# A change to a kernel

A Trainium2 kernel in Tile for eight cores. Each change is traced through the code before it is run; then its result is given, and at the end why.

## The inputs

From the reference program:

~~~python
D_MODEL = 1024
BATCH = 1
SEQ = 512
DEPTH = 2
N_MEM = 256
N_MIXERS = 2
N_GLA = (DEPTH + 1) // 2
N_CONV = DEPTH // 2
GLA_HEADS = 4
GLA_DK = 128
GLA_DV = 256
GLA_QK = GLA_HEADS * GLA_DK
GLA_V = GLA_HEADS * GLA_DV
GLA_GATE_RANK = 16
GLA_GATE_NORM = 16.0
GLA_CHUNK = 64
CONV_CH = D_MODEL
CONV_WIDTH = 31
MEM_HEADS = 4
MEM_DH = 128
MEM_W = MEM_HEADS * MEM_DH
D_FF = 2816
ALPHA = (2 * DEPTH) ** 0.25
BETA = (8 * DEPTH) ** -0.25
LN_EPS = 1e-5
RMS_EPS = 1e-6
GLA_IN = 2 * GLA_QK + 2 * GLA_V + GLA_GATE_RANK + MEM_W
GLA_OUT_IN = GLA_V + MEM_W
CONV_IN = 2 * CONV_CH + MEM_W
CONV_OUT_IN = CONV_CH + MEM_W
kernel_name = "hybrid_gla_conformer_deepnorm_memory"
_drawn_inputs = setup_float32
def setup_float32(seed: int = 0) -> dict:
    key = jax.random.key(0)
    ks = jax.random.split(key, 20)
    nrm = lambda k, shape, s: jax.random.normal(k, shape, jnp.float32) * s
    return {
        "x": nrm(ks[0], (BATCH, SEQ, D_MODEL), 1.0),
        "mem": nrm(ks[1], (BATCH, N_MEM, D_MODEL), 1.0),
        "ln_g": 1.0 + nrm(ks[2], (DEPTH, 3, D_MODEL), 0.01),
        "ln_b": nrm(ks[3], (DEPTH, 3, D_MODEL), 0.01),
        "ffn1_w_gu": nrm(ks[4], (DEPTH, D_MODEL, 2 * D_FF), D_MODEL ** -0.5),
        "ffn1_w_down": nrm(ks[5], (DEPTH, D_FF, D_MODEL), BETA * D_FF ** -0.5),
        "ffn2_w_gu": nrm(ks[6], (DEPTH, D_MODEL, 2 * D_FF), D_MODEL ** -0.5),
        "ffn2_w_down": nrm(ks[7], (DEPTH, D_FF, D_MODEL), BETA * D_FF ** -0.5),
        "mem_w_kv": nrm(ks[8], (DEPTH, D_MODEL, 2 * MEM_W), D_MODEL ** -0.5),
        "gla_w_in": nrm(ks[9], (N_GLA, D_MODEL, GLA_IN), D_MODEL ** -0.5),
        "gla_w_gate2": nrm(ks[10], (N_GLA, GLA_GATE_RANK, GLA_QK), GLA_GATE_RANK ** -0.5),
        "gla_b_gate": nrm(ks[11], (N_GLA, GLA_QK), 0.01),
        "gla_g_onorm": 1.0 + nrm(ks[12], (N_GLA, GLA_DV), 0.01),
        "gla_w_out": nrm(ks[13], (N_GLA, GLA_OUT_IN, D_MODEL), BETA * GLA_OUT_IN ** -0.5),
        "conv_w_in": nrm(ks[14], (N_CONV, D_MODEL, CONV_IN), D_MODEL ** -0.5),
        "conv_w_dw": nrm(ks[15], (N_CONV, CONV_WIDTH, CONV_CH), CONV_WIDTH ** -0.5),
        "conv_b_dw": nrm(ks[16], (N_CONV, CONV_CH), 0.01),
        "conv_ln_g": 1.0 + nrm(ks[17], (N_CONV, CONV_CH), 0.01),
        "conv_ln_b": nrm(ks[18], (N_CONV, CONV_CH), 0.01),
        "conv_w_out": nrm(ks[19], (N_CONV, CONV_OUT_IN, D_MODEL), BETA * CONV_OUT_IN ** -0.5),
    }
def setup_float32(seed=0):
    import zlib
    import numpy as np
    out = dict(_drawn_inputs(seed))
    spreads = {}
    factors = {'gla_w_gate2': 3.108,
     'gla_b_gate': 24.252,
     'gla_g_onorm': 55.629,
     'conv_b_dw': 8.0,
     'conv_ln_g': 53.668,
     'conv_ln_b': 54.165,
     'mem': 3.328,
     'mem_w_kv': 3.24}
    for name, (base, spread) in spreads.items():
        noise = np.random.default_rng([zlib.crc32(name.encode()), seed]).standard_normal(out[name].shape)
        drawn = base * np.exp(spread * noise) if base else spread * noise
        out[name] = __import__('jax').numpy.asarray(drawn.astype(out[name].dtype))
    for name, factor in factors.items():
        out[name] = (out[name] * factor).astype(out[name].dtype)
    return out
def setup_inputs():
    return {k: jnp.asarray(v).astype(jnp.bfloat16) for k, v in setup_float32(0).items()}
~~~

## The kernel

This version passes the check below. Parts that the changes do not touch are left out, as marked.

~~~python
from concourse import mybir
import concourse.bass as bass
BF = mybir.dt.bfloat16
F32 = mybir.dt.float32
I32 = mybir.dt.int32
ALU = mybir.AluOpType
ACT = mybir.ActivationFunctionType
GROUPS = [list(range(8))]
D = 1024
KC = 8
NH = 2
T = 256
J = 32
FF = 352
FW = (128, 128, 96)
ALPHA = 4.0 ** 0.25
# ... lines 17 to 22 stand in the diff
def input_shard_spec():
    return {
# ... lines 25 to 33 left out
class Kernel:
    def __init__(self, tc, ins, outs):
        self.tc, self.nc, self.ins, self.outs = tc, tc.nc, ins, outs
    def bank(self, name, dtype=F32, tag="mm"):
        n = 512 if dtype == F32 else 1024
        return (self.psA if tag == "mm" else self.psB).tile([128, n], dtype, name=name, tag=tag)
# ... lines 40 to 46 left out
        self.kv = xt.tile([128, 8, 2, 256], BF, name="kv")
        outs = [t for p in self.xr_bufs for t in p] + self.yr_bufs + self.gdst + self.cdst + [self.kv]
        self.ctx = self.tc.collective(replica_groups=GROUPS, shared_outs=[t[:] for t in outs], sems=N_SEMS)
        self.cc = self.ctx.__enter__()
# ... lines 51 to 54 left out
    def send(self, dst, src, **pattern):
        recv = self.cc.sems[self.sent]
        inc = self.cc.remote_dma_broadcast_einops(dst, src, remote_sem=recv, **pattern)
        self.cc.wait_inc(recv, inc, acquire=[dst])
        if self.sent == 0:
            self.ctx.__exit__(None, None, None)
        self.sent += 1
    def allgather(self, dst, src):
# ... lines 63 to 76 stand in the diff
        dn = self.wff.tile([128, 3, D], BF, name=f"{name}dn{l}", tag="dn")
        src = ins[f"{name}_w_gu"][l].rearrange("(c p) (two f) -> p c two f", p=128, two=2)
        cols = self.pid * FF
# ... lines 80 to 96 stand in the diff
        w = self.wmix.tile([128, 4, KC, 128], BF, name="gla_in")
        self.load_cols(w[:, 0], src, (pid >> 1) * 128, 128)
        self.load_cols(w[:, 1], src, (pid >> 1) * 128 + 512, 128)
        self.load_cols(w[:, 2], src, pid * 128 + 1024, 128)
        self.load_cols(w[:, 3], src, pid * 128 + 2048, 128)
        self.gla_in = w
    def load_qm(self, l):
        nc, ins = self.nc, self.ins
# ... lines 105 to 118 stand in the diff
        w = self.setup.tile([128, 2, KC, 128], BF, name="conv_in", tag="m_in")
# ... lines 120 to 146 stand in the diff
        nc.scalar.activation(out=m2[:], in_=mean, func=ACT.Square)
        v = self.small.tile([128, J], F32, name=f"{name}_v", tag="v")
        nc.vector.scalar_tensor_tensor(out=v[:], in0=e2, scalar=LN_EPS, in1=m2[:],
                                       op0=ALU.add, op1=ALU.subtract)
# ... lines 151 to 160 stand in the diff
        nc.vector.tensor_tensor(out=out, in0=t3[:], in1=b.unsqueeze(2).to_broadcast([128, KC, J]),
                                op=ALU.add)
    def residual_norm(self, h, ps, l, i):
# ... lines 164 to 169 left out
        zz = self.ztmp.tile([128, KC, 2, J], BF, name=f"{name}_zz", tag="zz")
# ... lines 171 to 179 left out
        self.xo[h] = xb[:]
# ... lines 181 to 186 left out
    def ffn(self, h, weights, l, i, chunk_outer=False):
        nc = self.nc
        gu, dn = weights
        name = f"f{l}{i}{h}"
        xr = self.xr[h]
        hid = self.hpool.tile([128, 3, T], BF, name=f"{name}_h", tag="hid")
        pss = [[None, None] for _ in range(3)]
        def bank(j, ab):
            if chunk_outer:
                pss[j][ab] = self.bank(f"{name}_gu{j}{ab}")[:, 0:T]
            elif ab == 0:
                p = self.bank(f"{name}_gu{j}")
# ... lines 199 to 215 stand in the diff
                    bank(j, ab)
            for c in range(KC):
# ... lines 218 to 226 stand in the diff
                for ab in range(2):
# ... lines 228 to 262 stand in the diff
        wkv = self.wmix.tile([128, 2, KC, 128], BF, name="wkv")
        for l in range(2):
            self.load(out=wkv[:, l], in_=ins["mem_w_kv"][l].rearrange("(c p) n -> p c n", p=128))
        m_in = self.setup.tile([128, 2, D], BF, name="m_in", tag="m_in")
        self.load(out=m_in[:], in_=ins["mem"][0].rearrange("(a p) d -> p a d", p=128))
        self.wkv, self.m_in = wkv, m_in
    def mem_kv(self):
        nc = self.nc
        wkv, m_in = self.wkv, self.m_in
        mt = self.setup.tile([128, KC, 256], BF, name="mt", tag="mt")
# ... lines 273 to 285 stand in the diff
        self.allgather(kv[:].rearrange("p r l m -> p r (l m)"), own[:].rearrange("p l m -> p (l m)"))
        yield
        self.v = []
        for l in range(2):
            v = self.wmix.tile([128, 2, 4, 128], BF, name=f"v{l}")
            pt = self.bank(f"v_ps{l}", BF)
# ... lines 292 to 298 stand in the diff
    def mem_attention(self, h, wqm, l, cat):
        nc = self.nc
        name = f"ma{l}{h}"
        xo = self.xo[h]
# ... lines 303 to 316 stand in the diff
        nc.vector.tensor_reduce(out=mx[:], in_=sc[:, 0:256], axis=mybir.AxisListType.X, op=ALU.max)
        nb = self.at.tile([128, 1], F32, name=f"{name}_nb", tag="manb")
        nc.vector.tensor_scalar(out=nb[:], in0=mx[:], scalar1=-scale, scalar2=None, op0=ALU.mult)
# ... lines 320 to 322 left out
        rs = self.at.tile([128, 1], F32, name=f"{name}_rs", tag="mars")
        nc.vector.reciprocal(out=rs[:], in_=sm[:])
        pn = self.at.tile([128, 256], BF, name=f"{name}_pn", tag="mapn")
        nc.vector.tensor_scalar(out=pn[:], in0=p[:], scalar1=rs[:], scalar2=None, op0=ALU.mult)
# ... lines 327 to 342 stand in the diff
        src = ins["gla_w_in"][0].rearrange("(c p) n -> p c n", p=128)
        wa = self.setup.tile([128, KC, 16], BF, name="wa", tag="wa")
        self.load(out=wa[:], in_=src[:, :, 3072:3088])
        w2 = self.setup.tile([16, 128], BF, name="w2", tag="w2")
# ... lines 347 to 353 stand in the diff
        for s in range(2):
# ... lines 355 to 361 stand in the diff
        mask = self.const.tile([128, 128], BF, name="att_mask")
        nc.gpsimd.memset(mask[:], 1.0)
# ... lines 364 to 367 left out
        keep = self.const.tile([128, T], BF, name="scan_keep")
        nc.gpsimd.memset(keep[:], 1.0)
# ... lines 370 to 377 stand in the diff
        xr = self.xr[h]
        name = f"gla{h}"
        g = self.gtmp
# ... lines 381 to 387 stand in the diff
        nc.scalar.activation(out=ab[:], in_=ps_g[:, 0:T], func=ACT.Abs, bias=self.b_gate)
        em = g.tile([128, T], F32, name=f"{name}_em", tag="g2")
        nc.scalar.activation(out=em[:], in_=ab[:], func=ACT.Exp, scale=-1.0)
        ln = g.tile([128, T], F32, name=f"{name}_ln", tag="g0")
# ... lines 392 to 409 left out
        qe = g.tile([128, T], BF, name=f"{name}_qe", tag="gqe")
        nc.vector.scalar_tensor_tensor(out=qe[:], in0=ps_qk[:, 0:T], scalar=128 ** -0.5, in1=e1[:],
                                       op0=ALU.mult, op1=ALU.mult)
        ke = g.tile([128, T], BF, name=f"{name}_ke", tag="gke")
        nc.vector.tensor_tensor(out=ke[:], in0=ps_qk[:, T:2 * T], in1=e2[:], op=ALU.mult)
        kd = g.tile([128, T], BF, name=f"{name}_kd", tag="gkd")
        last = e1[:].rearrange("p (n t) -> p n t", t=64)[:, :, 63:64]
        nc.vector.tensor_tensor(out=kd[:].rearrange("p (n t) -> p n t", t=64),
                                in0=ke[:].rearrange("p (n t) -> p n t", t=64),
                                in1=last.to_broadcast([128, T // 64, 64]), op=ALU.mult)
        yield
# ... lines 421 to 427 stand in the diff
        ps_r = self.bank(f"{name}_r")
        project(ps_r[:, 0:T], lambda c: w[:, 3, c])
        th = g.tile([128, T], F32, name=f"{name}_th", tag="g5")
        nc.scalar.activation(out=th[:], in_=ps_r[:, 0:T], func=ACT.Tanh, scale=0.5)
        tg = g.tile([128, T], F32, name=f"{name}_tg", tag="g6")
        nc.vector.tensor_scalar(out=tg[:], in0=th[:], scalar1=1.0, scalar2=self.g_half, op0=ALU.add, op1=ALU.mult)
        nc.vector.tensor_tensor(out=src[:, :, 1], in0=tg[:].rearrange("p (s j) -> p s j", j=J),
                                in1=ps_r[:, 0:T].rearrange("p (s j) -> p s j", j=J), op=ALU.mult)
# ... lines 436 to 483 stand in the diff
        self.got[h] = dst
        yield
    def gla_owner(self, h, cat, wout, l):
        nc = self.nc
        name = f"glo{h}"
        g = self.gtmp
        got = self.got[h]
        o, gs = got[:, :, 0], got[:, :, 1]
        sq = g.tile([128, 8, J], BF, name=f"{name}_sq", tag="osq")
        nc.scalar.activation(out=sq[:], in_=o, func=ACT.Square)
# ... lines 494 to 505 stand in the diff
                                    in1=rb, op=ALU.mult)
        yield
        yield from self.out_proj(h, cat, wout, l)
# ... lines 509 to 524 stand in the diff
    def conv_mix(self, h):
        nc = self.nc
        xr = self.xr[h]
        name = f"cv{h}"
        w = self.conv_in
# ... lines 530 to 536 stand in the diff
                nc.scalar.activation(out=th[:], in_=ps[:, T:2 * T], func=ACT.Tanh, scale=0.5)
                yield
        u0 = 30 + h * T
        nc.vector.scalar_tensor_tensor(out=self.ubuf[:, u0:u0 + T], in0=th[:], scalar=1.0, in1=ps[:, 0:T],
                                       op0=ALU.add, op1=ALU.mult)
        yield
# ... lines 543 to 549 stand in the diff
        src = self.ex.tile([128, 8, J], BF, name=f"{name}_src", tag="csrc")
        nc.scalar.activation(out=src[:], in_=po[:, 0:T].rearrange("p (s j) -> p s j", j=J), func=ACT.Identity,
                             bias=self.b_dw)
        self.alltoall(dst[:], src[:])
        self.got[h] = dst
        yield
    def conv_owner(self, h, cat, wout, l):
        nc = self.nc
        name = f"co{h}"
        got = self.got[h]
        zz = self.ztmp.tile([128, KC, 2, J], BF, name=f"{name}_zz", tag="zz")
        nc.scalar.activation(out=zz[:, :, 1], in_=got[:], func=ACT.Square)
        nc.vector.tensor_copy(zz[:, :, 0], got[:])
        n2 = self.ztmp.tile([128, KC, J], F32, name=f"{name}_n", tag="z")
        self.layer_norm(got[:], zz, self.cg_half, self.cb_half, n2[:], name)
        th = self.ztmp.tile([128, KC, J], F32, name=f"{name}_th", tag="t2")
        nc.scalar.activation(out=th[:], in_=n2[:], func=ACT.Tanh)
        nc.vector.scalar_tensor_tensor(out=cat[:, 0:8], in0=th[:], scalar=1.0, in1=n2[:], op0=ALU.add, op1=ALU.mult)
        yield
        yield from self.out_proj(h, cat, wout, l)
    def out_proj(self, h, cat, wout, l):
        nc = self.nc
# ... lines 572 to 595 stand in the diff
            nc.vector.tensor_copy(dst[:, 0:2], src[:, 0:2])
            nc.scalar.copy(out=dst[:, 2:4], in_=src[:, 2:4])
        self.xr[h] = xr
        xo = self.xpool.tile([128, KC, J], BF, name=f"xo0_{h}", tag=f"xb{h}")
        nc.vector.tensor_copy(xo[:].unsqueeze(1), xr[:, bass.ds(self.pid_v, 1)])
        self.xo[h] = xo[:]
    def constants(self):
        nc = self.nc
        from concourse.masks import make_identity
        self.ident = self.const.tile([128, 128], BF, name="ident")
        make_identity(nc, self.ident[:])
        self.quarter = self.const.tile([128, 128], BF, name="quarter")
        nc.vector.tensor_scalar(out=self.quarter[:], in0=self.ident[:], scalar1=0.25, scalar2=None, op0=ALU.mult)
        self.mean_w = self.const.tile([128, 128], BF, name="mean_w")
        nc.vector.memset(self.mean_w[:], 1.0 / D)
        self.rms_w = self.const.tile([128, 128], BF, name="rms_w")
        nc.vector.memset(self.rms_w[:], 1.0 / 256)
    def load_vectors(self):
# ... lines 614 to 631 stand in the diff
        nc.vector.tensor_scalar(out=half[:], in0=vec[:, 96:116], scalar1=0.5, scalar2=None, op0=ALU.mult)
        neg = self.const.tile([128, 1], F32, name="vec_neg")
        nc.vector.tensor_scalar(out=neg[:], in0=vec[:, 112:113], scalar1=-1.0, scalar2=None, op0=ALU.mult)
# ... lines 635 to 637 left out
    def store(self, h):
        nc = self.nc
        out = self.outs[0][0]
# ... lines 641 to 647 stand in the diff
        every = self.next_xr(h)[:].rearrange("p r c j -> p r (c j)")
# ... lines 649 to 653 left out
    def run(self):
# ... lines 655 to 657 left out
        with ExitStack() as st:
            pool = lambda n, b: st.enter_context(tc.sbuf_pool(name=n, bufs=b))
# ... lines 660 to 673 stand in the diff
            self.emit()
    def emit(self):
        nc = self.nc
# ... lines 677 to 752 stand in the diff
    Kernel(tc, ins, outs).run()
~~~

## The check

Each version is built for the chip and then run in the instruction-level simulator with its race detector on. The run must end, and the outputs must be finite and agree with the reference within bounds. A version can fail by a data race, a semaphore race, a deadlock, NaN or inf, wrong values, a read of memory that it has not written, or a refusal by the build. The simulator fills memory that was never written with NaN and refuses most reads of bytes that still belong to an earlier tile. Tile gives a tile its slot at its first write; tiles of one tag take their slots in the order in which the code first writes them, while other ready work may be reordered; a deadlock over slots is found when the kernel is built.

## Change 1, to the kernel above

~~~diff
--- before.py
+++ after.py
@@ -17,6 +17,7 @@
 LN_EPS = 1e-5
 RMS_EPS = 1e-6
 RSQRT_MAGIC = float(0x5F3759DF)
+RS_C, RS_A, RS_B = 0.37557039339563963, -3.334235360461588, 4.9968522774814685
 ALL = ("core_a", "core_b", "hbm")
 IN_FLIGHT = 4
 N_SEMS = 25
@@ -63,14 +64,26 @@
         self.send(dst, src, repeat="R p f -> S p R f")
     def alltoall(self, dst, src):
         self.send(dst, src, rearrange="R p S f -> S p R f")
+    def matmul(self, *args, **kw):
+        self.last_mm = self.nc.tensor.matmul(*args, **kw)
+    def transpose(self, *args):
+        self.last_mm = self.nc.tensor.transpose(*args)
     def load(self, out, in_):
         d = self.nc.sync.dma_start(out=out, in_=in_)
         if len(self.loads) >= IN_FLIGHT:
-            self.tc.add_manual_dep(
-                d.ins, self.loads[-IN_FLIGHT].ins.name,
-                mybir.DependencyInfo(mybir.DependencyClass.Sync, mybir.DependencyReason.DATA), reason="load pacing")
+            self.after(d, self.loads[-IN_FLIGHT])
         self.loads.append(d)
         return d
+    def after(self, later, earlier):
+        self.tc.add_manual_dep(
+            later.ins, earlier.ins.name,
+            mybir.DependencyInfo(mybir.DependencyClass.Sync, mybir.DependencyReason.DATA), reason="load pacing")
+    def later(self, out, in_):
+        self.waiting.append((out, in_))
+    def pump(self, n=1):
+        for _ in range(min(n, len(self.waiting))):
+            out, in_ = self.waiting.pop(0)
+            self.after(self.nc.sync.dma_start(out=out, in_=in_), self.last_mm)
     def load_ffn(self, name, l, by_chunk=False):
         nc, ins = self.nc, self.ins
         gu = self.wff.tile([128, KC, 2, FF], BF, name=f"{name}gu{l}", tag="gu")
@@ -80,17 +93,20 @@
         if by_chunk:
             for c in range(KC):
                 self.load(out=gu[:, c], in_=src[:, c, :, bass.ds(cols, FF)])
+                if c == 3:
+                    self.load_x(1)
         else:
-            for s in range(2):
-                for ab in range(2):
-                    self.load(out=gu[:, 4 * s:4 * s + 4, ab],
-                                      in_=src[:, 4 * s:4 * s + 4, ab, bass.ds(cols, FF)])
+            for ab in range(2):
+                for s in range(2):
+                    self.later(out=gu[:, 4 * s:4 * s + 4, ab],
+                               in_=src[:, 4 * s:4 * s + 4, ab, bass.ds(cols, FF)])
         wd = ins[f"{name}_w_down"][l]
         for k in range(3):
-            self.load(out=dn[0:FW[k], k], in_=wd[k * 128:k * 128 + FW[k]])
+            (self.load if by_chunk else self.later)(out=dn[0:FW[k], k], in_=wd[k * 128:k * 128 + FW[k]])
         return gu, dn
     def load_cols(self, tile_ap, src, col, width):
-        self.load(out=tile_ap, in_=src[:, :, bass.ds(col, width)])
+        for s in range(2):
+            self.later(out=tile_ap[:, 4 * s:4 * s + 4], in_=src[:, 4 * s:4 * s + 4, bass.ds(col, width)])
     def load_gla(self):
         nc, ins, pid = self.nc, self.ins, self.pid
         src = ins["gla_w_in"][0].rearrange("(c p) n -> p c n", p=128)
@@ -105,14 +121,14 @@
         src = ins["gla_w_in" if l == 0 else "conv_w_in"][0].rearrange("(c p) n -> p c n", p=128)
         c0 = 3088 if l == 0 else 2048
         w = (self.wmix if l == 0 else self.setup).tile([128, KC, 512], BF, name=f"wqm{l}", tag="wqm0" if l == 0 else "x_in")
-        for s in range(2):
-            self.load(out=w[:, 4 * s:4 * s + 4], in_=src[:, 4 * s:4 * s + 4, c0:c0 + 512])
+        for s in range(4):
+            self.later(out=w[:, 2 * s:2 * s + 2], in_=src[:, 2 * s:2 * s + 2, c0:c0 + 512])
         return w
     def load_out(self, l):
         src = self.ins["gla_w_out" if l == 0 else "conv_w_out"][0].rearrange("(k p) d -> p k d", p=128)
         w = self.wout.tile([128, 12, D], BF, name=f"wout{l}", tag="wout")
-        for k in (8, 10, 0, 2, 4, 6):
-            self.load(out=w[:, k:k + 2], in_=src[:, k:k + 2])
+        for k in (8, 9, 10, 11, 0, 1, 2, 3, 4, 5, 6, 7):
+            self.later(out=w[:, k], in_=src[:, k])
         return w
     def load_conv(self):
         src = self.ins["conv_w_in"][0].rearrange("(c p) n -> p c n", p=128)
@@ -120,27 +136,22 @@
         self.load_cols(w[:, 0], src, self.pid * 128, 128)
         self.load_cols(w[:, 1], src, self.pid * 128 + 1024, 128)
         self.conv_in = w
-    def rsqrt_newton(self, v, n, name):
-        nc = self.nc
-        y = self.small.tile([128, n], F32, name=f"{name}_y0", tag=f"rs_y{n}")
+    def rsqrt(self, v, n, name):
+        nc = self.nc
+        t = lambda k: self.small.tile([128, n], F32, name=f"{name}_{k}", tag=f"rs_{k}{n}")
+        y, q, w, p, r = t("y"), t("q"), t("w"), t("p"), t("r")
         nc.vector.tensor_scalar(out=y[:].bitcast(I32), in0=v.bitcast(I32), scalar1=-0.5,
                                 scalar2=RSQRT_MAGIC, op0=ALU.mult, op1=ALU.add)
-        for _ in range(2):
-            q = self.small.tile([128, n], F32, name=f"{name}_q", tag=f"rs_q{n}")
-            nc.vector.tensor_tensor(out=q[:], in0=y[:], in1=y[:], op=ALU.mult)
-            u = self.small.tile([128, n], F32, name=f"{name}_u", tag=f"rs_u{n}")
-            nc.vector.scalar_tensor_tensor(out=u[:], in0=q[:], scalar=-0.5, in1=v,
-                                           op0=ALU.mult, op1=ALU.mult)
-            y2 = self.small.tile([128, n], F32, name=f"{name}_y", tag=f"rs_y{n}")
-            nc.vector.scalar_tensor_tensor(out=y2[:], in0=u[:], scalar=1.5, in1=y[:],
-                                           op0=ALU.add, op1=ALU.mult)
-            y = y2
-        return y
+        nc.vector.tensor_tensor(out=q[:], in0=y[:], in1=y[:], op=ALU.mult)
+        nc.vector.tensor_tensor(out=w[:], in0=q[:], in1=v, op=ALU.mult)
+        nc.vector.scalar_tensor_tensor(out=p[:], in0=w[:], scalar=RS_A, in1=w[:], op0=ALU.add, op1=ALU.mult)
+        nc.vector.scalar_tensor_tensor(out=r[:], in0=p[:], scalar=RS_B, in1=y[:], op0=ALU.add, op1=ALU.mult)
+        return r
     def layer_norm(self, z, zz, g, b, out, name):
         nc = self.nc
         st = self.bank(f"{name}_st", tag="ln")
         for c in range(KC):
-            nc.tensor.matmul(st[:, 0:2 * J], lhsT=self.mean_w[:], rhs=zz[:, c],
+            self.matmul(st[:, 0:2 * J], lhsT=self.mean_w[:], rhs=zz[:, c],
                              start=c == 0, stop=c == KC - 1)
         mean, e2 = st[:, 0:J], st[:, J:2 * J]
         m2 = self.small.tile([128, J], F32, name=f"{name}_m2", tag="m2")
@@ -151,10 +162,10 @@
         t1 = self.ztmp.tile([128, KC, J], F32, name=f"{name}_t1", tag="t1")
         nc.vector.tensor_tensor(out=t1[:], in0=z, in1=mean.unsqueeze(1).to_broadcast([128, KC, J]),
                                 op=ALU.subtract)
-        rstd = self.rsqrt_newton(v[:], J, name)
+        rstd = self.rsqrt(v[:], J, name)
         t2 = self.ztmp.tile([128, KC, J], F32, name=f"{name}_t2", tag="t2")
-        nc.vector.tensor_tensor(out=t2[:], in0=t1[:], in1=g.unsqueeze(2).to_broadcast([128, KC, J]),
-                                op=ALU.mult)
+        nc.vector.scalar_tensor_tensor(out=t2[:], in0=t1[:], scalar=RS_C,
+                                       in1=g.unsqueeze(2).to_broadcast([128, KC, J]), op0=ALU.mult, op1=ALU.mult)
         t3 = self.ztmp.tile([128, KC, J], F32, name=f"{name}_t3", tag="t1")
         nc.vector.tensor_tensor(out=t3[:], in0=t2[:],
                                 in1=rstd[:].unsqueeze(1).to_broadcast([128, KC, J]), op=ALU.mult)
@@ -199,17 +210,20 @@
                 pss[j] = [p[:, 0:T], p[:, T:2 * T]]
         def mm(j, ab, c):
             w = FW[j]
-            nc.tensor.matmul(pss[j][ab][0:w], lhsT=gu[:, c, ab, j * 128:j * 128 + w], rhs=xr[:, :, c, :],
+            self.matmul(pss[j][ab][0:w], lhsT=gu[:, c, ab, j * 128:j * 128 + w], rhs=xr[:, :, c, :],
                              start=c == 0, stop=c == KC - 1)
-        def act(j):
+        us = [None] * 3
+        def gate(j):
             w = FW[j]
-            a, b = pss[j][0][0:w], pss[j][1][0:w]
-            th = self.hpool.tile([128, T], F32, name=f"{name}_th", tag="th")
+            a = pss[j][0][0:w]
+            th = self.hpool.tile([128, T], F32, name=f"{name}_th{j}", tag="th")
             nc.scalar.activation(out=th[0:w], in_=a, func=ACT.Tanh, scale=0.5)
-            u = self.hpool.tile([128, T], F32, name=f"{name}_u", tag="u")
-            nc.vector.scalar_tensor_tensor(out=u[0:w], in0=th[0:w], scalar=1.0, in1=a,
+            us[j] = self.hpool.tile([128, T], F32, name=f"{name}_u{j}", tag="u")
+            nc.vector.scalar_tensor_tensor(out=us[j][0:w], in0=th[0:w], scalar=1.0, in1=a,
                                            op0=ALU.add, op1=ALU.mult)
-            nc.vector.tensor_tensor(out=hid[0:w, j], in0=u[0:w], in1=b, op=ALU.mult)
+        def up(j):
+            w = FW[j]
+            nc.vector.tensor_tensor(out=hid[0:w, j], in0=us[j][0:w], in1=pss[j][1][0:w], op=ALU.mult)
         if chunk_outer:
             for j in range(3):
                 for ab in range(2):
@@ -218,9 +232,12 @@
                 for j in range(3):
                     for ab in range(2):
                         mm(j, ab, c)
+                if c in (3, 5):
+                    yield
             for j in range(3):
-                act(j)
-            for _ in range(6):
+                gate(j)
+                up(j)
+            for _ in range(4):
                 yield
         else:
             for j in range(3):
@@ -228,35 +245,49 @@
                     bank(j, ab)
                     for c in range(KC):
                         mm(j, ab, c)
-                    if ab == 1:
-                        act(j)
+                    (up if ab else gate)(j)
                     yield
         ysrc = self.ex.tile([128, 8, KC, J], BF, name=f"{name}_ys", tag="ysrc")
         yr = self.yr_bufs[h]
-        for c2 in range(4):
-            ps = self.bank(f"{name}_y{c2}")
+        banks = [None] * 4
+        def down(c2, ks):
+            if ks[0] == 0:
+                banks[c2] = self.bank(f"{name}_y{c2}")
+            for k in ks:
+                for cc in range(2):
+                    c, w = 2 * c2 + cc, FW[k]
+                    self.matmul(banks[c2][:, cc * T:(cc + 1) * T], lhsT=dn[0:w, k, c * 128:(c + 1) * 128],
+                                rhs=hid[0:w, k], start=k == 0 and cc == 0, stop=k == 2, skip_group_check=True)
+        def evac(c2):
             for cc in range(2):
-                c = 2 * c2 + cc
-                for k in range(3):
-                    w = FW[k]
-                    nc.tensor.matmul(ps[:, cc * T:(cc + 1) * T], lhsT=dn[0:w, k, c * 128:(c + 1) * 128],
-                                     rhs=hid[0:w, k], start=k == 0, stop=k == 2)
-            dst = ysrc[:, :, 2 * c2:2 * c2 + 2, :]
-            src = ps[:].rearrange("p (c s j) -> p s c j", c=2, j=J)
-            if c2 % 2 == 0:
-                nc.scalar.copy(out=dst, in_=src)
-            else:
-                nc.vector.tensor_copy(dst, src)
-            if c2 == 3:
-                self.alltoall(yr[:], ysrc[:].rearrange("p s c j -> p s (c j)"))
-            yield
+                dst = ysrc[:, :, 2 * c2 + cc, :]
+                src = banks[c2][:, cc * T:(cc + 1) * T].rearrange("p (s j) -> p s j", j=J)
+                if cc:
+                    nc.scalar.copy(out=dst, in_=src)
+                else:
+                    nc.vector.tensor_copy(dst, src)
+        down(0, (0, 1))
+        down(1, (0, 1))
+        yield
+        down(0, (2,))
+        evac(0)
+        down(1, (2,))
+        evac(1)
+        yield
+        down(2, (0, 1, 2))
+        evac(2)
+        yield
+        down(3, (0, 1, 2))
+        evac(3)
+        self.alltoall(yr[:], ysrc[:].rearrange("p s c j -> p s (c j)"))
+        yield
         self.yr[h] = yr
     def ffn_norm(self, h, l, i):
         nc = self.nc
         yr = self.yr[h]
         ps = self.bank(f"fs{l}{i}{h}", tag="ln")
         for r in range(8):
-            nc.tensor.matmul(ps[:, 0:KC * J], lhsT=self.quarter[:], rhs=yr[:, r], start=r == 0, stop=r == 7)
+            self.matmul(ps[:, 0:KC * J], lhsT=self.quarter[:], rhs=yr[:, r], start=r == 0, stop=r == 7)
         yield from self.residual_norm(h, ps[:, 0:KC * J], l, i)
     def load_mem(self):
         ins = self.ins
@@ -273,13 +304,13 @@
         for a in range(2):
             pt = self.bank(f"mt_ps{a}", BF)
             for c in range(KC):
-                nc.tensor.transpose(pt[:, c * 128:(c + 1) * 128], m_in[:, a, c * 128:(c + 1) * 128], self.ident[:])
+                self.transpose(pt[:, c * 128:(c + 1) * 128], m_in[:, a, c * 128:(c + 1) * 128], self.ident[:])
             nc.vector.tensor_copy(mt[:, :, a * 128:(a + 1) * 128], pt[:].rearrange("p (c t) -> p c t", c=KC))
         own = self.setup.tile([128, 2, 256], BF, name="kv_own", tag="kv_own")
         ps = self.bank("kv_ps")
         for l in range(2):
             for c in range(KC):
-                nc.tensor.matmul(ps[:, l * 256:(l + 1) * 256], lhsT=wkv[:, l, c], rhs=mt[:, c],
+                self.matmul(ps[:, l * 256:(l + 1) * 256], lhsT=wkv[:, l, c], rhs=mt[:, c],
                                  start=c == 0, stop=c == KC - 1)
         nc.scalar.copy(out=own[:], in_=ps[:].rearrange("p (l m) -> p l m", l=2))
         kv = self.kv
@@ -292,7 +323,7 @@
             ptv = pt[:].rearrange("p (k h d) -> p k h d", k=2, h=4)
             for k in range(2):
                 for hd in range(4):
-                    nc.tensor.transpose(ptv[:, k, hd], kv[:, 4 + hd, l, k * 128:(k + 1) * 128], self.ident[:])
+                    self.transpose(ptv[:, k, hd], kv[:, 4 + hd, l, k * 128:(k + 1) * 128], self.ident[:])
             nc.vector.tensor_copy(v[:], ptv)
             self.v.append(v)
         yield
@@ -303,14 +334,14 @@
         ps = self.bank(f"{name}_q", tag="mm")
         for hd in range(4):
             for c in range(KC):
-                nc.tensor.matmul(ps[:, hd * J:(hd + 1) * J], lhsT=wqm[:, c, hd * 128:(hd + 1) * 128], rhs=xo[:, c],
+                self.matmul(ps[:, hd * J:(hd + 1) * J], lhsT=wqm[:, c, hd * 128:(hd + 1) * 128], rhs=xo[:, c],
                                  start=c == 0, stop=c == KC - 1)
         q = self.at.tile([128, 4, J], BF, name=f"{name}_qs", tag="maq")
-        nc.vector.tensor_copy(q[:], ps[:, 0:128].rearrange("p (h j) -> p h j", h=4))
+        nc.scalar.copy(out=q[:], in_=ps[:, 0:128].rearrange("p (h j) -> p h j", h=4))
         yield
         sc = self.bank(f"{name}_s", tag="mm")
         for hd in range(4):
-            nc.tensor.matmul(sc[hd * J:(hd + 1) * J, 0:256], lhsT=q[:, hd], rhs=self.kv[:, hd, l],
+            self.matmul(sc[hd * J:(hd + 1) * J, 0:256], lhsT=q[:, hd], rhs=self.kv[:, hd, l],
                              start=True, stop=True, tile_position=(0, hd * J))
         scale = 128 ** -0.5
         mx = self.at.tile([128, 1], F32, name=f"{name}_mx", tag="mamx")
@@ -327,16 +358,16 @@
         yield
         pt = self.bank(f"{name}_pt", BF, tag="mm")
         for k in range(2):
-            nc.tensor.transpose(pt[:, k * 128:(k + 1) * 128], pn[:, k * 128:(k + 1) * 128], self.ident[:])
+            self.transpose(pt[:, k * 128:(k + 1) * 128], pn[:, k * 128:(k + 1) * 128], self.ident[:])
         pts = self.at.tile([128, 2, 128], BF, name=f"{name}_pts", tag="mapts")
-        nc.vector.tensor_copy(pts[:], pt[:, 0:256].rearrange("p (k t) -> p k t", k=2))
+        nc.scalar.copy(out=pts[:], in_=pt[:, 0:256].rearrange("p (k t) -> p k t", k=2))
         yield
         o = self.bank(f"{name}_o", tag="mm")
         for hd in range(4):
             for k in range(2):
-                nc.tensor.matmul(o[:, hd * J:(hd + 1) * J], lhsT=self.v[l][:, k, hd],
+                self.matmul(o[:, hd * J:(hd + 1) * J], lhsT=self.v[l][:, k, hd],
                                  rhs=pts[:, k, hd * J:(hd + 1) * J], start=k == 0, stop=k == 1)
-        nc.vector.tensor_copy(cat[:, 8:12], o[:, 0:128].rearrange("p (h j) -> p h j", h=4))
+        nc.scalar.copy(out=cat[:, 8:12], in_=o[:, 0:128].rearrange("p (h j) -> p h j", h=4))
         yield
     def gla_prep(self):
         nc, ins = self.nc, self.ins
@@ -347,7 +378,7 @@
         self.load(out=w2[:], in_=ins["gla_w_gate2"][0])
         pt = self.bank("wa_ps", BF)
         for c in range(KC):
-            nc.tensor.transpose(pt[0:16, c * 128:(c + 1) * 128], wa[:, c], self.ident[:])
+            self.transpose(pt[0:16, c * 128:(c + 1) * 128], wa[:, c], self.ident[:])
         wat = self.setup.tile([16, D], BF, name="wat", tag="mt")
         nc.vector.tensor_copy(wat[:], pt[0:16, :])
         wg = self.wmix.tile([128, KC, 128], BF, name="wg")
@@ -355,7 +386,7 @@
             ps = self.bank(f"wg_ps{s}")
             for c in range(4):
                 cc = 4 * s + c
-                nc.tensor.matmul(ps[:, c * 128:(c + 1) * 128], lhsT=wat[:, cc * 128:(cc + 1) * 128], rhs=w2[:],
+                self.matmul(ps[:, c * 128:(c + 1) * 128], lhsT=wat[:, cc * 128:(cc + 1) * 128], rhs=w2[:],
                                  start=True, stop=True)
             nc.vector.tensor_copy(wg[:, 4 * s:4 * s + 4], ps[:].rearrange("p (c n) -> p c n", c=4))
         self.wg = wg
@@ -370,8 +401,6 @@
         for n in range(T // 64):
             nc.gpsimd.memset(keep[:, n * 64:n * 64 + 1], 0.0)
         self.keep = keep
-        self.vm = self.const.tile([128, 2, 2, 128], BF, name="vm")
-        nc.gpsimd.memset(self.vm[:], 0.0)
         self.state = self.const.tile([128, 128], F32, name="state")
     def gla_mix(self, h):
         nc = self.nc
@@ -381,7 +410,7 @@
         w = self.gla_in
         def project(ps, lhs):
             for c in range(KC):
-                nc.tensor.matmul(ps, lhsT=lhs(c), rhs=xr[:, :, c, :], start=c == 0, stop=c == KC - 1)
+                self.matmul(ps, lhsT=lhs(c), rhs=xr[:, :, c, :], start=c == 0, stop=c == KC - 1)
         ps_g = self.bank(f"{name}_g")
         project(ps_g[:, 0:T], lambda c: self.wg[:, c])
         ab = g.tile([128, T], F32, name=f"{name}_ab", tag="g0")
@@ -421,7 +450,7 @@
         ps_v = self.bank(f"{name}_v")
         project(ps_v[:, 0:T], lambda c: w[:, 2, c])
         vt = g.tile([128, T], BF, name=f"{name}_vt", tag="gvt")
-        nc.vector.tensor_copy(vt[:], ps_v[:, 0:T])
+        nc.scalar.copy(out=vt[:], in_=ps_v[:, 0:T])
         yield
         src = self.ex.tile([128, 8, 2, J], BF, name=f"{name}_src", tag="gsrc")
         dst = self.gdst[h]
@@ -436,48 +465,48 @@
         yield
         pv = self.bank(f"{name}_pv", BF)
         for i in range(2):
-            nc.tensor.transpose(pv[:, i * 128:(i + 1) * 128], vt[:, i * 128:(i + 1) * 128], self.ident[:])
+            self.transpose(pv[:, i * 128:(i + 1) * 128], vt[:, i * 128:(i + 1) * 128], self.ident[:])
         v = g.tile([128, 2, 128], BF, name=f"{name}_vs", tag="gv")
         nc.vector.tensor_copy(v[:], pv[:, 0:256].rearrange("p (i d) -> p i d", i=2))
-        vm = self.vm
-        for e in range(2):
-            nc.vector.tensor_copy(vm[64 * e:64 * e + 64, :, e], v[64 * e:64 * e + 64])
         yield
         ps_a = self.bank(f"{name}_a")
         for i in range(2):
-            nc.tensor.matmul(ps_a[:, i * 128:(i + 1) * 128], lhsT=ke[:, i * 128:(i + 1) * 128],
+            self.matmul(ps_a[:, i * 128:(i + 1) * 128], lhsT=ke[:, i * 128:(i + 1) * 128],
                              rhs=qe[:, i * 128:(i + 1) * 128], start=True, stop=True)
         pt = self.bank(f"{name}_kt", BF)
         for i in range(2):
-            nc.tensor.transpose(pt[:, i * 128:(i + 1) * 128], kd[:, i * 128:(i + 1) * 128], self.ident[:])
+            self.transpose(pt[:, i * 128:(i + 1) * 128], kd[:, i * 128:(i + 1) * 128], self.ident[:])
         kt = g.tile([128, 2, 128], BF, name=f"{name}_kts", tag="gkt")
         nc.scalar.copy(out=kt[:], in_=pt[:, 0:256].rearrange("p (i d) -> p i d", i=2))
         at = g.tile([128, 2, 128], BF, name=f"{name}_at", tag="gat")
         nc.vector.tensor_tensor(out=at[:], in0=ps_a[:, 0:256].rearrange("p (i t) -> p i t", i=2),
                                 in1=self.mask[:].unsqueeze(1).to_broadcast([128, 2, 128]), op=ALU.mult)
         yield
-        ps_u = self.bank(f"{name}_u")
+        ps_u = [self.bank(f"{name}_u{e}") for e in range(2)]
         for i in range(2):
-            nc.tensor.matmul(ps_u[:, i * 256:(i + 1) * 256], lhsT=kt[:, i], rhs=vm[:, i], start=True, stop=True)
+            for e in range(2):
+                rows = slice(64 * e, 64 * e + 64)
+                self.matmul(ps_u[e][:, i * 128:(i + 1) * 128], lhsT=kt[rows, i], rhs=v[rows, i], start=True, stop=True)
+        inc = lambda n: ps_u[n % 2][:, n // 2 * 128:(n // 2 + 1) * 128]
         sb = {}
         for n in range(4):
             if h == 0 and n == 0:
-                nc.vector.tensor_copy(self.state[:], ps_u[:, 0:128])
+                nc.vector.tensor_copy(self.state[:], inc(0))
                 continue
             s = g.tile([128, 128], BF, name=f"{name}_sb{n}", tag=f"gsb{n}")
-            nc.vector.tensor_copy(s[:], self.state[:])
+            nc.scalar.copy(out=s[:], in_=self.state[:])
             sb[n] = s
             if not (h == 1 and n == 3):
                 nc.vector.scalar_tensor_tensor(out=self.state[:], in0=self.state[:], scalar=e1[:, n * 64 + 63:n * 64 + 64],
-                                               in1=ps_u[:, n * 128:(n + 1) * 128], op0=ALU.mult, op1=ALU.add)
+                                               in1=inc(n), op0=ALU.mult, op1=ALU.add)
         yield
         ps_o = self.bank(f"{name}_o")
         for i in range(2):
-            nc.tensor.matmul(ps_o[:, i * 128:(i + 1) * 128], lhsT=v[:, i], rhs=at[:, i], start=True, stop=False,
+            self.matmul(ps_o[:, i * 128:(i + 1) * 128], lhsT=v[:, i], rhs=at[:, i], start=True, stop=False,
                              skip_group_check=True)
             for n in (2 * i, 2 * i + 1):
                 if n in sb:
-                    nc.tensor.matmul(ps_o[:, n * 64:(n + 1) * 64], lhsT=sb[n][:], rhs=qe[:, n * 64:(n + 1) * 64],
+                    self.matmul(ps_o[:, n * 64:(n + 1) * 64], lhsT=sb[n][:], rhs=qe[:, n * 64:(n + 1) * 64],
                                      start=False, stop=True, skip_group_check=True)
         nc.vector.tensor_copy(src[:, :, 0], ps_o[:, 0:T].rearrange("p (s j) -> p s j", j=J))
         self.alltoall(dst[:].rearrange("p r a j -> p r (a j)"), src[:].rearrange("p s a j -> p s (a j)"))
@@ -494,12 +523,12 @@
         ps = self.bank(f"{name}_ms", tag="ln")
         sqv = sq[:].rearrange("p (hd e) j -> p e hd j", e=2)
         for e in range(2):
-            nc.tensor.matmul(ps[:, 0:4 * J], lhsT=self.rms_w[:], rhs=sqv[:, e], start=e == 0, stop=e == 1)
+            self.matmul(ps[:, 0:4 * J], lhsT=self.rms_w[:], rhs=sqv[:, e], start=e == 0, stop=e == 1)
         v = g.tile([128, 4 * J], F32, name=f"{name}_v", tag="ov")
         nc.vector.tensor_scalar(out=v[:], in0=ps[:, 0:4 * J], scalar1=RMS_EPS, scalar2=None, op0=ALU.add)
         y = g.tile([128, 8, J], F32, name=f"{name}_og", tag="oy")
-        nc.vector.tensor_tensor(out=y[:], in0=o, in1=gs, op=ALU.mult)
-        rs = self.rsqrt_newton(v[:], 4 * J, name)
+        nc.vector.scalar_tensor_tensor(out=y[:], in0=o, scalar=RS_C, in1=gs, op0=ALU.mult, op1=ALU.mult)
+        rs = self.rsqrt(v[:], 4 * J, name)
         rb = rs[:].rearrange("p (hd j) -> p hd j", j=J)
         for e in range(2):
             nc.vector.tensor_tensor(out=cat[:, e:8:2], in0=y[:].rearrange("p (hd e) j -> p e hd j", e=2)[:, e],
@@ -509,16 +538,18 @@
     def conv_prep(self):
         nc, ins = self.nc, self.ins
         wd = self.setup.tile([31, 128], BF, name="wdw", tag="wdw")
-        nc.scalar.dma_start(out=wd[:], in_=ins["conv_w_dw"][0])
+        nc.gpsimd.dma_start(out=wd[:], in_=ins["conv_w_dw"][0])
         yield
         pt = self.bank("wd_ps", BF)
-        nc.tensor.transpose(pt[:, 0:31], wd[:], self.ident[0:31, 0:31])
+        self.transpose(pt[:, 0:31], wd[:], self.ident[0:31, 0:31])
         wt = self.const.tile([128, 31], F32, name="wdt")
         nc.vector.tensor_scalar(out=wt[:], in0=pt[:, 0:31], scalar1=0.5, scalar2=None, op0=ALU.mult)
         dg = self.wmix.tile([128, 31, 128], BF, name="diag")
+        self.diag = dg
         for k in range(31):
-            nc.vector.tensor_scalar(out=dg[:, k], in0=self.ident[:], scalar1=wt[:, k:k + 1], scalar2=None, op0=ALU.mult)
-        self.diag = dg
+            nc.scalar.mul(dg[:, k], self.ident[:], wt[:, k:k + 1])
+            if k % 3 == 2:
+                yield
         self.ubuf = self.const.tile([128, 30 + NH * T], BF, name="ubuf")
         nc.gpsimd.memset(self.ubuf[:, 0:30], 0.0)
         yield
@@ -530,7 +561,7 @@
         ps = self.bank(f"{name}_ag")
         for s in (1, 0):
             for c in range(KC):
-                nc.tensor.matmul(ps[:, s * T:(s + 1) * T], lhsT=w[:, s, c], rhs=xr[:, :, c, :],
+                self.matmul(ps[:, s * T:(s + 1) * T], lhsT=w[:, s, c], rhs=xr[:, :, c, :],
                                  start=c == 0, stop=c == KC - 1)
             if s == 1:
                 th = self.gtmp.tile([128, T], F32, name=f"{name}_th", tag="g5")
@@ -543,7 +574,7 @@
         dst = self.cdst[h]
         po = self.bank(f"{name}_o")
         for k in range(31):
-            nc.tensor.matmul(po[:, 0:T], lhsT=self.diag[:, k], rhs=self.ubuf[:, h * T + k:h * T + k + T],
+            self.matmul(po[:, 0:T], lhsT=self.diag[:, k], rhs=self.ubuf[:, h * T + k:h * T + k + T],
                              start=k == 0, stop=k == 30)
             if k == 15:
                 yield
@@ -572,24 +603,22 @@
         ps = self.bank(f"op{l}{h}", tag="ln")
         for c in range(KC):
             for n, k in enumerate((8, 9, 10, 11, 0, 1, 2, 3, 4, 5, 6, 7)):
-                nc.tensor.matmul(ps[:, c * J:(c + 1) * J], lhsT=wout[:, k, c * 128:(c + 1) * 128], rhs=cat[:, k],
+                self.matmul(ps[:, c * J:(c + 1) * J], lhsT=wout[:, k, c * 128:(c + 1) * 128], rhs=cat[:, k],
                                  start=n == 0, stop=n == 11)
             if c == 3:
                 yield
         yield from self.residual_norm(h, ps[:, 0:KC * J], l, 1)
-    def load_x(self):
-        nc = self.nc
-        self.x_in = self.setup.tile([128, 4, D], BF, name="x_in", tag="x_in")
+    def load_x(self, h):
         src = self.ins["x"][0].rearrange("(a p) d -> p a d", p=128)
-        for a in range(4):
-            (nc.scalar if a % 2 else nc.sync).dma_start(out=self.x_in[:, a], in_=src[:, a])
+        for a in (2 * h, 2 * h + 1):
+            (self.nc.scalar if a % 2 else self.nc.sync).dma_start(out=self.x_in[:, a], in_=src[:, a])
     def transpose_x(self, h):
         nc = self.nc
         xr = self.next_xr(h)
         for i in range(2):
-            pt = self.bank(f"xt_ps{h}{i}", BF)
+            pt = self.bank(f"xt_ps{h}{i}", BF, tag="ln")
             for c in range(KC):
-                nc.tensor.transpose(pt[:, c * 128:(c + 1) * 128], self.x_in[:, 2 * h + i, c * 128:(c + 1) * 128],
+                self.transpose(pt[:, c * 128:(c + 1) * 128], self.x_in[:, 2 * h + i, c * 128:(c + 1) * 128],
                                     self.ident[:])
             dst = xr[:, 4 * i:4 * i + 4]
             src = pt[:].rearrange("p (c r j) -> p r c j", c=KC, j=J)
@@ -614,18 +643,18 @@
         nc, ins = self.nc, self.ins
         rows = self.setup.tile([128, 128], BF, name="rows", tag="rows")
         nc.vector.memset(rows[:], 0.0)
-        nc.scalar.dma_start(out=rows[0:48], in_=ins["ln_g"].rearrange("l i (c p) -> (l i c) p", p=128))
-        nc.scalar.dma_start(out=rows[48:96], in_=ins["ln_b"].rearrange("l i (c p) -> (l i c) p", p=128))
-        nc.scalar.dma_start(out=rows[96:104], in_=ins["conv_ln_g"].rearrange("l (c p) -> (l c) p", p=128))
-        nc.scalar.dma_start(out=rows[104:112], in_=ins["conv_ln_b"].rearrange("l (c p) -> (l c) p", p=128))
-        nc.scalar.dma_start(out=rows[112:113], in_=ins["gla_b_gate"][:, :])
-        nc.scalar.dma_start(out=rows[113:114], in_=ins["conv_b_dw"][:, :])
-        nc.scalar.dma_start(out=rows[114:115], in_=ins["gla_g_onorm"][:, :])
+        nc.gpsimd.dma_start(out=rows[0:48], in_=ins["ln_g"].rearrange("l i (c p) -> (l i c) p", p=128))
+        nc.gpsimd.dma_start(out=rows[48:96], in_=ins["ln_b"].rearrange("l i (c p) -> (l i c) p", p=128))
+        nc.gpsimd.dma_start(out=rows[96:104], in_=ins["conv_ln_g"].rearrange("l (c p) -> (l c) p", p=128))
+        nc.gpsimd.dma_start(out=rows[104:112], in_=ins["conv_ln_b"].rearrange("l (c p) -> (l c) p", p=128))
+        nc.gpsimd.dma_start(out=rows[112:113], in_=ins["gla_b_gate"][:, :])
+        nc.gpsimd.dma_start(out=rows[113:114], in_=ins["conv_b_dw"][:, :])
+        nc.gpsimd.dma_start(out=rows[114:115], in_=ins["gla_g_onorm"][:, :])
         self.rows = rows
     def vectors(self):
         nc, rows = self.nc, self.rows
         pt = self.bank("rows_ps", BF)
-        nc.tensor.transpose(pt[:, 0:128], rows[:], self.ident[:])
+        self.transpose(pt[:, 0:128], rows[:], self.ident[:])
         vec = self.const.tile([128, 128], F32, name="vec")
         nc.vector.tensor_copy(vec[:], pt[:, 0:128])
         half = self.const.tile([128, 20], F32, name="vec_half")
@@ -641,7 +670,7 @@
         pt = self.bank(f"st_ps{h}", tag="ln")
         for c in range(KC):
             s, k = c // 2, c % 2
-            nc.tensor.matmul(pt[s * J:(s + 1) * J, k * 128:(k + 1) * 128], lhsT=self.xo[h][:, c], rhs=self.ident[:],
+            self.matmul(pt[s * J:(s + 1) * J, k * 128:(k + 1) * 128], lhsT=self.xo[h][:, c], rhs=self.ident[:],
                              start=True, stop=True, tile_position=(0, s * J))
         own = self.ex.tile([128, 256], BF, name=f"st_own{h}", tag="st_own")
         nc.vector.tensor_copy(own[:], pt[:, 0:256])
@@ -660,14 +689,14 @@
             self.const, self.wmix, self.wout = pool("const", 1), pool("wmix", 1), pool("wout", 1)
             self.wff = pool("wff", 2)
             self.setup = pool("setup", 1)
-            self.small, self.ztmp = pool("small", 4), pool("ztmp", 2)
+            self.small, self.ztmp = pool("small", 2), pool("ztmp", 2)
             self.xpool, self.hpool = pool("xpool", 2), pool("hpool", 2)
             self.ex, self.at, self.gtmp = pool("ex", 2), pool("at", 1), pool("gtmp", 1)
             self.catp = pool("cat", 2)
             self.psA = st.enter_context(tc.psum_pool(name="psA", bufs=6))
             self.psB = st.enter_context(tc.psum_pool(name="psB", bufs=2))
             self.xr, self.xo, self.yr, self.got = [None] * NH, [None] * NH, [None] * NH, [None] * NH
-            self.loads = []
+            self.loads, self.waiting = [], []
             self.xt = pool("xt", 1)
             self.open_exchanges()
             st.enter_context(tc.manual_schedule(engines={E.PE, E.Pool}))
@@ -677,76 +706,82 @@
         def do(gen, n=1):
             for _ in range(n):
                 next(gen)
+                self.pump()
         def done(gen):
             for _ in gen:
-                pass
+                self.pump()
         def weave(main, side, at):
             k = 0
             for _ in main:
                 k += 1
+                self.pump()
                 do(side, at.get(k, 0))
         cat = lambda l, h: self.catp.tile([128, 12, J], BF, name=f"cat{l}{h}", tag="cat")
-        SIDE = {3: 1, 5: 1}
-        self.load_x()
+        SIDE = {3: 1, 4: 1}
+        self.x_in = self.setup.tile([128, 4, D], BF, name="x_in", tag="x_in")
+        self.load_x(0)
+        warm = self.small.tile([128, 1], F32, name="warm", tag="warm")
+        nc.vector.memset(warm[:], 0.0)
+        nc.scalar.activation(out=warm[:], in_=warm[:], func=ACT.Tanh)
         self.pid = nc.sync.partition_id()
         self.pid_v = nc.vector.partition_id()
+        self.constants()
+        pw = self.bank("warm_ps")
+        for _ in range(24):
+            self.matmul(pw[:, 0:128], lhsT=self.mean_w[:], rhs=self.rms_w[:], start=True, stop=True)
         f1 = self.load_ffn("ffn1", 0, by_chunk=True)
-        self.constants()
         self.load_vectors()
         conv_prep = self.conv_prep()
         do(conv_prep)
         self.load_mem()
         self.load_gla()
+        wqm0 = self.load_qm(0)
         self.transpose_x(0)
+        fa = self.ffn(0, f1, 0, 0, chunk_outer=True)
+        do(fa, 2)
         self.transpose_x(1)
-        done(self.ffn(0, f1, 0, 0, chunk_outer=True))
+        done(fa)
         self.vectors()
         kv = self.mem_kv()
         do(kv)
         self.gla_prep()
-        wqm0 = self.load_qm(0)
         wout0 = self.load_out(0)
         f2 = self.load_ffn("ffn2", 0)
-        na = self.ffn_norm(0, 0, 0)
-        weave(self.ffn(1, f1, 0, 0), na, {2: 1, 4: 1})
+        self.pump(3)
+        weave(self.ffn(1, f1, 0, 0), self.ffn_norm(0, 0, 0), SIDE)
         do(kv)
         self.load_conv()
         wqm1 = self.load_qm(1)
         nb = self.ffn_norm(1, 0, 0)
         ca, cb = cat(0, 0), cat(0, 1)
-        ma, mb = self.mem_attention(0, wqm0, 0, ca), None
-        ga = self.gla_mix(0)
-        do(ma); do(ga); do(ma); do(ga)
-        do(nb); do(ga, 2); do(nb); do(ma); do(ga); do(ma); do(ga)
-        mb = self.mem_attention(1, wqm0, 0, cb)
-        do(mb)
-        done(conv_prep)
-        do(ga); do(mb); do(ga); do(mb); do(ga); do(mb)
+        ma, mb = self.mem_attention(0, wqm0, 0, ca), self.mem_attention(1, wqm0, 0, cb)
+        ga, gb = self.gla_mix(0), self.gla_mix(1)
+        oa, ob = self.gla_owner(0, ca, wout0, 0), self.gla_owner(1, cb, wout0, 0)
+        do(ga, 3); do(nb); do(ga); do(nb); do(ga); do(ma); do(ga, 2); do(ma); do(ga); do(ma); do(ga); do(ma)
+        do(gb, 2); do(oa); do(gb); do(oa, 2); do(gb); do(oa); do(gb, 2); do(gb); do(mb); do(gb); do(mb); do(gb)
+        do(mb, 2)
         f3 = self.load_ffn("ffn1", 1)
-        gb = self.gla_mix(1)
-        do(gb, 2)
-        oa = self.gla_owner(0, ca, wout0, 0)
-        do(gb); do(oa); do(gb, 2); do(oa, 2); do(gb); do(oa)
-        do(gb, 3)
-        ob = self.gla_owner(1, cb, wout0, 0)
-        weave(self.ffn(0, f2, 0, 2), ob, {2: 1, 4: 2, 6: 1})
+        fa = self.ffn(0, f2, 0, 2)
+        do(fa); do(ob); do(fa); do(ob, 2); do(fa); do(ob); do(conv_prep)
+        for _ in fa:
+            self.pump()
+            do(conv_prep)
         wout1 = self.load_out(1)
         weave(self.ffn(1, f2, 0, 2), self.ffn_norm(0, 0, 2), SIDE)
+        done(conv_prep)
         f4 = self.load_ffn("ffn2", 1)
         weave(self.ffn(0, f3, 1, 0), self.ffn_norm(1, 0, 2), SIDE)
         weave(self.ffn(1, f3, 1, 0), self.ffn_norm(0, 1, 0), SIDE)
         nb = self.ffn_norm(1, 1, 0)
         ca, cb = cat(1, 0), cat(1, 1)
-        ma = self.mem_attention(0, wqm1, 1, ca)
-        va = self.conv_mix(0)
-        do(ma); do(va); do(ma); do(va); do(nb); do(va); do(nb); do(ma); do(va); do(ma)
-        mb = self.mem_attention(1, wqm1, 1, cb)
-        do(mb)
-        vb = self.conv_mix(1)
-        oa = self.conv_owner(0, ca, wout1, 1)
-        do(mb); do(oa); do(mb); do(vb, 2); do(mb); do(oa, 2); do(vb, 2); do(oa)
-        ob = self.conv_owner(1, cb, wout1, 1)
-        weave(self.ffn(0, f4, 1, 2), ob, {1: 1, 3: 2, 5: 1})
+        ma, mb = self.mem_attention(0, wqm1, 1, ca), self.mem_attention(1, wqm1, 1, cb)
+        va, vb = self.conv_mix(0), self.conv_mix(1)
+        oa, ob = self.conv_owner(0, ca, wout1, 1), self.conv_owner(1, cb, wout1, 1)
+        do(va, 2); do(ma); do(nb); do(va); do(nb); do(va); do(ma, 3)
+        do(vb, 2); do(oa); do(vb, 2); do(oa, 2); do(mb); do(oa); do(mb, 2); do(ob); do(mb)
+        do(ob, 2)
+        self.pump(len(self.waiting))
+        weave(self.ffn(0, f4, 1, 2), ob, {1: 1})
         weave(self.ffn(1, f4, 1, 2), self.ffn_norm(0, 1, 2), SIDE)
         done(self.ffn_norm(1, 1, 2))
 def kernel(tc, ins, outs):
~~~

### Trace

1. Hunks in diff order.
 - Constants `RS_C, RS_A, RS_B`.
 - Wrappers `matmul`/`transpose` record `last_mm`; `later`/`pump` queue weight DMAs and tie each one to `last_mm`.
 - `load_ffn`, `load_cols`, `load_qm`, `load_out` use the queue in smaller pieces (tags `gu`, `dn`, `wqm0`, `x_in`, `m_in`, `wout`).
 - `rsqrt` replaces two Newton steps (tags `rs_*`); `RS_C` moves into `layer_norm` and `gla_owner`.
 - `ffn`: `gate`/`up` split, two yields in the chunk loop, `down`/`evac` with one start per bank.
 - Several copies move from DVE to ACT.
 - GLA drops `vm`; `ps_u` becomes two banks with 64-row operands.
 - `conv_prep`: diagonal built by `nc.scalar.mul`, with yields; DMA on gpsimd.
 - `load_x(h)` per half; `transpose_x` in tag `ln`; vector loads on gpsimd.
 - Pool `small` 4 to 2; `emit` reordered, with warm-up work.

2. Deferred loads: is any tile read before its DMA is emitted? `load_gla` queues 4×2 = 8 and `load_qm(0)` 4, so 12. The chunked `ffn` yields 2 + 4 + 4 = 10 times, giving 10 pumps; `do(kv)` makes 11, leaving one. `load_out(0)` adds 12 and `f2` adds 4 + 3 = 7: 20. `self.pump(3)` leaves 17. The next weave gives 10 main and 2 side pumps, leaving 5, all of `f2`. So `gla_in`, `wqm0` and `wout0` are fully written in code before `ga`, `ma` and `oa`.

3. Continuing: the second `do(kv)` leaves 4. `load_conv` adds 4, `load_qm(1)` 4: 12. The line beginning `do(ga, 3); do(nb)` makes 15 pumps, so the queue empties, `f2` first. `f3` adds 7; the steps up to the first loose `do(conv_prep)` give 1+1+1+2+1+1+1 = 8. `load_out(1)` adds 12, and its weave pumps 12. `f4` adds 7, and the next weave pumps 12. Every weight is emitted before its reader; the final `self.pump(len(self.waiting))` finds nothing.

4. Can a queued DMA close a cycle over slots? `gu` has two slots, first written f1, f2, f3, f4. The f3 DMAs follow `ffn(1, f1, ...)`; the f4 DMAs follow `ffn(1, f2, ...)`. `wout1` follows the last step of `ob`. `wqm1` in tag `x_in` follows both `transpose_x`; `conv_in` in `m_in` follows `mem_kv`. Each old tile's readers are already emitted, and the added dependency points at an earlier matmul, so every edge runs backwards in code order. The first non-empty pump is in `do(fa, 2)`, after the warm-up matmuls set `last_mm`.

5. Do the generators get the right number of steps? The old `emit` gives `ga` and `gb` 9 steps each, owners 4, attention 4, `nb` 2, conv mix 4. New `ga`: 3+1+1+2+1+1 = 9. New `gb`: 2+1+1+2+1+1+1 = 9. `oa` 1+2+1, `ob` 1+2+1, `mb` 1+1+2. In layer 1, `va` 2+1+1, `vb` 2+2, `ma` 1+3, `mb` 1+2+1, `oa` 1+2+1, and `ob` 1+2 plus one in `{1: 1}`. `conv_prep` has 11 more yields after its first (k = 2, 5, ..., 29, then the end); 1 + 7 are taken and `done(conv_prep)` finishes. No generator is overrun.

6. Does the new order feed consumers? `got[0]` is set in the ninth `ga` step, before `do(oa)`. `ma` has filled `ca[:, 8:12]` before the `out_proj` part of `oa`; in layer 1 the fourth `do(mb)` stands before `do(ob, 2)`. `mb` first runs after both steps of `nb`, so its lazy `xo = self.xo[h]` is current. `ubuf` and `diag` are finished before `va`.

7. Cross-core buffers: does the reorder let a peer overwrite `yr`, `xr` or `gdst` early? Sends for one half still chain FFN, norm, gather, mixer, owner, with each send consuming the previous receipt. `gdst` and `cdst` serve each half once. The number of sends is unchanged, and each indexes its own `self.cc.sems[self.sent]`.

8. `down` accumulation: k=0, cc=0 has start and clears the bank's bits; k=0, cc=1 without start finds clear bits and overwrites; k=1 and 2 add. The Trainium skill's PSUM page allows exactly this when only the first matmul in the bank carries the flag and columns are disjoint. All 128 output partitions are written, so all four quadrants are cleared. Banks y0 and y1 are distinct, so their interleaving is harmless.

9. `gate(j)` reads columns 0:T while PE may begin T:2T of the same bank: is this a bank conflict? These are different engines on one tile, and Tile orders same-bank accesses within a tensor, so the `ab=1` matmuls wait. The start at `ab=1` clears bits, not data, and the first group is complete. The two `evac` copies, DVE and ACT on one bank, are ordered likewise.

10. `ps_u`: e=0 uses partitions 0:64 and e=1 uses 64:128 of both `kt` and `v`. Unordered writes from two row tiles of one tiling mode into one bank × quadrant would collide, as the PSUM page warns; here e selects the bank, so each row tile has its own. `inc(n)` gives bank n%2, columns 128·(n//2), matching n = 2i+e. Starts at 0 and 64 are legal row positions. No `tile_position` is passed; whether the builder infers it is not printed, a small residual risk.

11. PSUM slots: the chunked FFN holds all six `mm` banks when `transpose_x(1)` is issued between chunks 5 and 6. Had that used `mm`, PE would stall on itself; it uses `tag="ln"`, and `psB` has two slots whose only readers are copies. `warm_ps` has no reader after its matmuls. In GLA at most a few banks are live, and `ps_u` adds one.

12. `rsqrt`: w = y²v, p = (w+A)w, r = (p+B)y. At w=1, C(B+A+1) = 0.3756·2.6626 = 1.000. At 1.07: 0.96677 against 0.96674. At 0.93: 1.03692 against 1.03695. The factor C enters once in `t2` and once in `y`. Accuracy is far below bfloat16 rounding.

13. Operands: `wt` is F32 [128,31], so `wt[:, k:k + 1]` is a per-partition scale for ACT, which takes pointer scales. Plain gpsimd DMAs into `rows` and `wd` touch only SBUF and HBM, and the `rows` memset precedes them in code. The `self.state` copy on ACT precedes the in-place DVE update, which Tile tracks. `warm` is memset before its activation; `mean_w` and `rms_w` come from `constants()` before the warm matmuls. `load_x(1)` runs at c == 3 of f1's load, before `transpose_x(1)`. `rsqrt` has 5 tags of each size in `small` at 2 buffers, 6400 bytes against 7680 for the old three at 4, so space shrinks.

14. Weighing: no fault is established. The riskiest new accesses are the queued weights, closed by the pump count ahead of each reader, and the 64-row matmuls, closed by `ps_u[e]` giving each row tile its own bank. Remaining doubt lies in builder acceptance of the inferred row position and the pointer operand of `nc.scalar.mul`. The forecast is a pass.

Verdict before the run: it passes the check (chance of passing: 86 in 100).

### Result

The version passed the check.

## Why change 1 passed

A near version deadlocked:

~~~text
concourse.bass_interp.DeadlockException: Deadlock detected!
Tile xt_ps10_306 (needed by I-307, InstMatmult from kernel.py::70) is waiting for a slot of tag 'mm' of pool 'psA' (bufs=6); all of that tag's slots are held by f000_gu00_262, f000_gu01_263, f000_gu10_264, f000_gu11_265, f000_gu20_266, f000_gu21_267.
If the tiles on a line above must be live at the same time, raise bufs= for their tag or give some of them another tag.
Core 0, ins I-308, InstMatmult from kernel.py::70 deadlocked waiting for instruction I-307, InstMatmult from kernel.py::70 to start in instruction I-308
[cut]
~~~

From that version to this one:

~~~diff
--- before.py
+++ after.py
@@ -617,5 +617,5 @@
         xr = self.next_xr(h)
         for i in range(2):
-            pt = self.bank(f"xt_ps{h}{i}", BF)
+            pt = self.bank(f"xt_ps{h}{i}", BF, tag="ln")
             for c in range(KC):
                 self.transpose(pt[:, c * 128:(c + 1) * 128], self.x_in[:, 2 * h + i, c * 128:(c + 1) * 128],
~~~

The change moves `self.transpose_x(1)` into the middle of the first FFN. With `chunk_outer`, `bank(j, ab)` asks for 3 × 2 = 6 `mm` banks, and the matmuls of chunk 0, their first writes, take the slots, which is all of `psA` (`bufs=6`). They are released only after `gate(j)` and `up(j)` have read them, and those need the matmuls of chunks 6 and 7. `do(fa, 2)` stops after chunk 5, and PE keeps program order under `manual_schedule(engines={E.PE, E.Pool})`, so the transposes stand ahead of the matmuls that would free a slot.

`pt = self.bank(f"xt_ps{h}{i}", BF, tag="ln")` keeps this right: the tiles come from `psB`, which has two slots. Its only earlier tiles are those of `transpose_x(0)`, freed by copies that need no later PE work.

The near version lacks only that tag. Its message names `xt_ps10_306`, needed by I-307, waiting for tag `mm` while `f000_gu00_262` to `f000_gu21_267` hold all six slots; I-308 then waits for I-307. The slot rule comes from the message, the PE order from the code. That version yields no program, so nothing of it reaches a chip. Before the change `transpose_x` also used `mm`, but both calls ran before the FFN opened its banks. How the passing version behaves on a chip is not run.

The trace in hindsight. The forecast was right. Step 11 holds the deciding point and foresaw the near version's deadlock, though it left out the `manual_schedule` line that fixes PE order. One phrase there is too broad: `psB` "has two slots whose only readers are copies". That holds at that point; later `ln` tiles such as `st` are also read by `scalar_tensor_tensor` and `Square`. The pump, step and byte counts recompute as stated. In step 12 the polynomial at 1.07 gives 0.96676, not 0.96677, which changes nothing. Step 1 is wrong that `load_ffn` uses smaller pieces: its seven queued pieces keep their size and only change order, and with `by_chunk` it does not use the queue. Steps 5 and 7 lean on left-out parts of `residual_norm`. The pass settles, for the build and simulator, the doubts over 64-row operands without `tile_position` and the pointer operand of `nc.scalar.mul`.

To carry over. When work is moved between the steps of a generator on an engine held to program order, count the PSUM slots of its tag that are open at that point, and check that the moved work does not need one of them that is freed only by later work on the same engine.
